# A change to a kernel

A Trainium2 kernel in raw Bass. Each change is traced through the code before it is run; then its result is given, and at the end why.

## The inputs

From the reference program:

~~~python
D_MODEL = 1024
BATCH = 1
SEQ = 512
DEPTH = 2
DEC_BATCH = 8
DEC_SEQ = 1
PAST_LEN = 4096
PAGE_SIZE = 128
N_A_LAYERS = DEPTH // 2
N_B_LAYERS = DEPTH - N_A_LAYERS
N_DENSE = (DEPTH + 1) // 2
N_MOE = DEPTH // 2
DN_HEADS = 6
DN_DK = 128
DN_DV = 128
DN_QK_DIM = DN_HEADS * DN_DK
DN_V_DIM = DN_HEADS * DN_DV
CONV_W = 4
CONV_DIM = 2 * DN_QK_DIM + DN_V_DIM
CHUNK = 64
MLA_HEADS = 6
Q_LORA = 384
KV_LORA = 256
QK_NOPE = 128
QK_ROPE = 64
V_HEAD = 128
ROPE_THETA = 10000.0
Q_BLOCK = 128
MLA_SCALE = (QK_NOPE + QK_ROPE) ** -0.5
N_MEM = 256
MEM_HEADS = 4
MEM_HD = 64
MEM_DIM = MEM_HEADS * MEM_HD
MIX_WIDTH = DN_V_DIM + MEM_DIM
IN_A = CONV_DIM + DN_V_DIM + 2 * DN_HEADS + MEM_DIM
IN_B = Q_LORA + MEM_DIM
D_FF = 2816
N_EXPERTS = 8
TOP_K = 2
D_FF_E = 1408
EPS = 1e-6
kernel_name = "yoco_gdn_mla_memory_decoder_step"
F32 = jnp.float32
~~~

The reference program's inputs, by name, type and shape:

~~~text
x_prompt: float32 [1, 512, 1024]
x_sample: float32 [8, 1, 1024]
cache_mem_k: float32 [2, 8, 256, 4, 64]
cache_mem_v: float32 [2, 8, 256, 4, 64]
cache_ckv: float32 [320, 128, 256]
cache_kpe: float32 [320, 128, 64]
state_delta: float32 [1, 8, 6, 128, 128]
state_conv: float32 [1, 8, 3, 2304]
page_table: int32 [8, 32]
mem_prompt: float32 [1, 256, 1024]
g_mix: float32 [2, 1024]
g_ffn: float32 [2, 1024]
g_final: float32 [1024]
w_in_a: float32 [1, 1024, 3340]
conv_w: float32 [1, 4, 2304]
a_log: float32 [1, 6]
dt_bias: float32 [1, 6]
g_onorm: float32 [1, 128]
w_in_b: float32 [1, 1024, 640]
g_qlora: float32 [1, 384]
w_q_b: float32 [1, 384, 1152]
g_kv: float32 [1024]
w_kv_a: float32 [1024, 320]
g_ckv: float32 [256]
w_uk: float32 [256, 6, 128]
w_uv: float32 [256, 6, 128]
g_mem: float32 [2, 1024]
w_mem_kv: float32 [2, 1024, 512]
w_out: float32 [2, 1024, 1024]
w_gate: float32 [1, 1024, 2816]
w_up: float32 [1, 1024, 2816]
w_down: float32 [1, 2816, 1024]
w_router: float32 [1, 1024, 8]
we_gate: float32 [1, 8, 1024, 1408]
we_up: float32 [1, 8, 1024, 1408]
we_down: float32 [1, 8, 1408, 1024]
~~~

## The kernel

This version passes the check below. Parts that the changes do not touch are left out, as marked.

~~~python
from contextlib import ExitStack
import concourse.bass as bass
from concourse import mybir
F32 = mybir.dt.float32
F32R = mybir.dt.float32r
U8 = mybir.dt.uint8
I32 = mybir.dt.int32
ALU = mybir.AluOpType
ACT = mybir.ActivationFunctionType
X = mybir.AxisListType.X
P = 128
D = 1024
KT = D // P
S = 512
NB = 8
T = S + NB
HALF = T // 2
HALVES = [(0, HALF), (HALF, T)]
# ... lines 19 to 25 left out
MEM = 256
# ... lines 27 to 32 left out
QHP = KV + ROPE
FE = 1408
FB = FE // P
DENSE_PARTS = 2
NE = 8
PAGES = 32
GP = 8
# ... lines 40 to 43 left out
TSLOTS = 4
QB = 32
# ... lines 46 to 50 left out
GC = GP * QB
WS = 11
DS = 4
DENSE_WS = 8
GU_HIGH, D_HIGH = WS - DENSE_WS, 2
DENSE_USES = [len(range(s, 2 * FB, DENSE_WS)) for s in range(WS)]
# ... lines 57 to 62 stand in the diff
EX_LOADS = 2 * EX_PAIRS + 1
EX_AHEAD = 4
# ... lines 65 to 75 left out
NORM_MIX0, NORM_FFN0, NORM_KV, NORM_MIX1, NORM_FFN1, NORM_FINAL = range(6)
# ... lines 77 to 87 left out
def build(nc, a, o):
    (y_prompt, y_sample, p_delta, p_conv, p_ckv, p_kpe, p_mem_k, p_mem_v, s_delta, s_conv, s_ckv, s_kpe) = o
    with ExitStack() as ctx:
# ... lines 91 to 97 left out
        def rounded(name, shape, over, at=0):
            return nc.alloc_sbuf_tensor_at(name, [P] + list(shape), F32R, offset=base[over] + at)[:]
# ... lines 100 to 103 left out
        hT = fixed("hT", [P, KT, T])
        w_ring = fixed("w_ring", [P, WS, KT, P])
# ... lines 106 to 172 left out
        npass, upto1, upto2, first = bit(NE), bit(4 + NE), bit(4 + NE), bit(NE)
# ... lines 174 to 181 left out
        arena = fixed("arena", [P, arena_bytes // 4])
        def place(at, *shape):
            n = 1
            for s in shape:
                n *= s
            assert at % 4 == 0 and at + 4 * n <= arena_bytes, (at, shape)
            v = arena[:, at // 4:at // 4 + n]
            if len(shape) == 2:
                v = v.rearrange("p (a b) -> p a b", a=shape[0])
            if len(shape) == 3:
                v = v.rearrange("p (a b c) -> p a b c", a=shape[0], b=shape[1])
            return v, at + 4 * n
# ... lines 194 to 215 left out
        cout, _ = place(q, 2, 512)
        EG, q = place(q, S)
        DT, q = place(q, S)
        t1, _ = place(q, S)
# ... lines 220 to 226 left out
        Vb0, _ = place(q, NB, 2, MEM)
# ... lines 228 to 231 left out
        def placed(name, q, *shape):
            _, end = place(q, *shape)
            return rounded(name, shape, "arena", q), end
# ... lines 235 to 237 left out
        hL = rounded("hL", [KT, T], "hT")
        d_high, q = placed("d_high", q, D_HIGH, FB * P)
        sg, q = place(q, 2, T)
        down_sum, q = place(q, 2, HALF)
        assert q <= D_RING
        square0, _ = place(0, KT, T)
# ... lines 244 to 250 stand in the diff
        back, _ = place(q, 10, D)
        htok, _ = place(q, 5, D)
        eact, q = placed("eact", q, FB, 2, SLOTS)
        eh, q = placed("eh", q, KT, 2, SLOTS)
# ... lines 255 to 279 left out
        wuk, q = place(q, 2, H * P)
        assert q - after_mq1 >= 4 * (TSLOTS - 1) * GP * QHP
        wuv, q = place(q, 2, H * P)
# ... lines 283 to 285 left out
        mla0 = q
# ... lines 287 to 290 left out
        sq1, q = place(q, 3, T)
# ... lines 292 to 298 stand in the diff
        vtok, q = place(q, NT, H * P)
        Pa, q = place(q, NT, S)
        PTa, q = place(q, NT, S)
        page_slots, after_pages = place(mla0, PSLOTS - NG, GP * QHP)
        q = after_pages
        turned_last, after_pages = place(q, GP * QHP)
        turned3, _ = place(after_mq1, TSLOTS - 1, GP * QHP)
        turned = [turned3[:, k, :] for k in range(TSLOTS - 1)] + [turned_last]
        fourfold, _ = place(0, 4, 4 * QB)
# ... lines 308 to 337 left out
        w_loaded = [sem(f"w_loaded{i}") for i in range(WS)]
        w_used = [sem(f"w_used{i}") for i in range(WS)]
# ... lines 340 to 350 left out
        wkv_in = sem("wkv_in")
# ... lines 352 to 356 left out
        h_ready = sem("h_ready")
# ... lines 358 to 408 left out
        pexpT_ready = sem("pexpT_ready")
# ... lines 410 to 416 left out
        high = sem("high")
        split = sem("split")
        h_high = sem("h_high")
        h_split = sem("h_split")
# ... lines 421 to 459 left out
        w_uses = [0] * WS
# ... lines 461 to 466 stand in the diff
            n = uses[b]
            uses[b] += 1
            if n:
                pe.wait_ge(bank_free[b], n)
            if signal is None:
                fulls[b] += 1
                signal = bank_full[b], fulls[b]
            result[key] = (b, n) + signal
            return bank[b]
# ... lines 476 to 479 left out
        def filled(eng, key):
            b, _, s, v = result[key]
# ... lines 482 to 485 left out
        def freed(eng, key):
            b, n, _, _ = result[key]
            eng.wait_ge(bank_free[b], n + 1)
        def weights_block(pe, key, rhs, spans, before=None):
            s = w_turn[0] % WS
            w_turn[0] += 1
            n = w_uses[s]
            w_uses[s] += 1
            w_order.append((key, s, n))
            pe.wait_ge(w_loaded[s], 16 * (n + 1))
            out = [claim(pe, (key, i), (w_used[s], n + 1)) for i in range(len(spans))]
            for kt in range(KT):
                if before is not None:
                    before(kt)
                for i, (lo, hi) in enumerate(spans):
# ... lines 501 to 506 stand in the diff
            i = m - 2 * FB
            return d_ring[:, i % DS], d_low[:, i % DS], d_high[:, i % D_HIGH]
        def block_used(eng, e, m, back=0):
            f0, w0, d0 = loops["dense"]
            if m < 2 * FB:
                s = m % DENSE_WS
                eng.wait_ge(w_used[s], e * DENSE_USES[s] + w0[s] + m // DENSE_WS + 1 - back * DENSE_USES[s])
# ... lines 514 to 516 left out
        def last_in(ring, m):
            first, total = (0, 2 * FB) if m < 2 * FB else (2 * FB, KT)
# ... lines 519 to 523 left out
        def expert_parts(m):
            if m < 2 * FB:
                j, half = gu_load(m)
                raw_pair, low_pair = gu_slots[j % EX_SLOTS]
                top = ex_high[m % EX_HIGH][:, 0:KT * P].rearrange("p (k c) -> p k c", k=KT)
            else:
                j, half = divmod(m - 2 * FB, 2)
                raw_pair, low_pair = down_slots[j % EX_DOWN]
                top = ex_high[m % EX_HIGH].rearrange("p (k c) -> p k c", k=FB)
            c = slice(half * P, (half + 1) * P)
            return raw_pair[:, :, c], low_pair[:, :, c], top
        def expert_loaded(eng, p, m):
            w0, d0, _ = loops["ex_loads"]
            if m < 2 * FB:
                j, _ = gu_load(m)
# ... lines 539 to 541 left out
                eng.wait_ge(w_loaded[s], p * 16 * (EX_USES[s] + single) + 16 * w0[s] + arrived)
# ... lines 543 to 545 left out
        def expert_done(eng, p, m, back=0):
            eng.wait_ge(high_free, p * BLOCKS + (EX_HIGH + m + 1 - back * BLOCKS))
# ... lines 548 to 553 stand in the diff
                        g = kt % 4
                        mm = pe.matmul(bank_of((key, hf))[g * QB:(g + 1) * QB, 0:HALF], weights[:, kt, :], src[:, kt, lo:hi],
# ... lines 556 to 558 left out
            def lane_sums(key, weights, src, wait_for):
# ... lines 560 to 564 left out
            def square_pair(i, src, kt0, nth):
                pe.wait_ge(sq_done, nth + kt0 + 2)
                lane_pair(("part", i), ones[:, 0:QB].unsqueeze(1).to_broadcast([P, KT, QB]), src, kt0)
            def stream_parts(i, before):
                lane_sums(("part", i), ones[:, 0:QB].unsqueeze(1).to_broadcast([P, KT, QB]), hT,
                          lambda kt: pe.wait_ge(sq_done, before + kt + 1))
            def stream_total(i, at=(None, None)):
                for hf, (lo, hi) in enumerate(HALVES):
                    freed(pe, (("part", i), hf))
                    b = claim(pe, ("ssq", i, hf), pinned=at[hf])
                    pe.matmul(b[:, 0:HALF], ones, rstd[:, lo:hi], start=True, stop=True).then_inc(full(("ssq", i, hf)), 1)
# ... lines 576 to 578 left out
            def norm_sum(i, nth, ktiles, src):
                pe.wait_ge(sq_done, nth)
# ... lines 581 to 909 left out
            def head_spread(h):
                for hf, (lo, hi) in enumerate(HALVES):
                    pe.wait_ge(on_root, hf + 1)
# ... lines 913 to 929 stand in the diff
                per = [8] * 4 + [7] * 4
                for b in (4, 5):
                    f0[b] += 1
                for e in range(parts):
# ... lines 934 to 946 stand in the diff
                                stream_total(NORM_FFN0, (4, 5))
                            mm = product([bank[(2 * k + hf) % 8][:, 0:HALF] for hf in range(2)], low[:, kt, :], top[:, kt, :],
                                         [hL[:, kt, lo:hi] for lo, hi in HALVES], [hH[:, kt, lo:hi] for lo, hi in HALVES],
                                         kt == 0, kt == KT - 1)
                        mm.then_inc(w_used[s], 1)
# ... lines 952 to 958 stand in the diff
                        for f in range(FB):
                            c = slice(f * P, (f + 1) * P)
                            mm = product([bank[(4 * FB + 2 * i + hf) % 8][:, 0:HALF] for hf in range(2)], low[:, c], top[:, c],
                                         [actL[:, f, lo:hi] for lo, hi in HALVES], [actH[:, f, lo:hi] for lo, hi in HALVES],
                                         f == 0, f == FB - 1)
                        mm.then_inc(d_used[i % DS], 1)
                for b in range(8):
                    uses[b] += parts * per[b]
                for s in range(WS):
# ... lines 968 to 973 stand in the diff
            mem_queries(0)
# ... lines 975 to 1010 left out
            for blk in range(KT):
                weights_block(pe, ("o", 0, blk), hT, HALVES, mixed if blk == 0 else None)
# ... lines 1013 to 1015 left out
            while w_turn[0] % WS:
# ... lines 1017 to 1023 stand in the diff
                    for kt0 in range(0, KT, 2):
                        square_pair(NORM_KV, square1, kt0, 2 * KT)
# ... lines 1026 to 1035 stand in the diff
            for hf, (lo, hi) in enumerate(HALVES):
                b = claim(pe, ("kper", hf))
                pe.matmul(b[:, 0:HALF], rotT, raw[:, 2, lo:hi], start=True, stop=True).then_inc(full(("kper", hf)), 1)
# ... lines 1039 to 1056 left out
            for j in range(3):
# ... lines 1058 to 1063 left out
                for hf, (lo, hi) in enumerate(HALVES):
                    freed(pe, ("qp", j, hf))
                    b = claim(pe, ("qpr", j, hf))
                    pe.matmul(b[:, 0:HALF], rotT, sq1[:, j, lo:hi], start=True, stop=True).then_inc(full(("qpr", j, hf)), 1)
            pe.wait_ge(wkv_in, 32)
# ... lines 1069 to 1160 left out
            for c in range(CHUNKS + 2):
# ... lines 1162 to 1168 left out
                for blk in range(CB + RB):
# ... lines 1170 to 1178 left out
                        largest_spread(c - 1)
                    if c >= 3 and c % 2 and blk == 7:
# ... lines 1181 to 1191 stand in the diff
                            mm.then_inc(groups_used, 1)
            lanes[0] = 8
# ... lines 1194 to 1213 left out
            def lane_parts(kt0):
                square_pair(NORM_FFN1, square2, kt0, 3 * KT + 5)
                pe.wait_ge(h_ready, 4 * KT + kt0 + 2)
# ... lines 1217 to 1258 left out
            pe.wait_ge(bank_free[7], uses[7])
# ... lines 1260 to 1266 stand in the diff
            def expert_product(out, low, top, x, first, last, slot_used):
                if first:
                    pe.matmul(out[:, 0:2 * SLOTS], top, x.rearrange("p a b -> p (a b)"), start=True, stop=False)
                mm = pe.matmul(out[:, 0:SLOTS], low, x[:, 0, :], start=False, stop=False)
                if slot_used is not None:
# ... lines 1272 to 1276 left out
            with pe.Fori(0, PASSES) as p:
                with pe.If(p < n_passes):
                    for m in range(2 * FB):
# ... lines 1280 to 1282 left out
                        _, low, top = expert_parts(m)
                        pe.wait_ge(split, p * BLOCKS + split0 + m + 1)
# ... lines 1285 to 1300 left out
                    for i in range(KT):
                        bk = 4 + i % 2
                        j, half = divmod(i, 2)
                        _, low, top = expert_parts(2 * FB + i)
                        pe.wait_ge(split, p * BLOCKS + split0 + 2 * FB + i + 1)
# ... lines 1306 to 1315 left out
        def _(dve):
            steps = [0]
            def link(ins):
# ... lines 1319 to 1324 stand in the diff
                    link(dve.reciprocal(rstd, rstd))
                for kt in range(KT):
                    dve.scalar_tensor_tensor(out=hT[:, kt, :], in0=xT[:, kt, :], scalar=gains[:, kt, GAIN[g]:GAIN[g] + 1],
                                             in1=rstd, op0=ALU.mult, op1=ALU.mult).then_inc(h_ready, 1)
# ... lines 1329 to 1353 left out
            dve.wait_ge(table_in, 16 * GP)
# ... lines 1355 to 1520 left out
            def mem_norm(l, m):
                Pm = mem_bufs[l][0]
                for j in range(2):
# ... lines 1524 to 1526 left out
                    for i in range(2):
                        p = Pm[m % 2][2 * j + i]
                        ins = dve.tensor_scalar(p, p, msum[:, m, j, i:i + 1], None, ALU.mult)
                    ins.then_inc(ms_norm, 1)
            def mem_keys(l, n):
                _, _, Kb, prod, _ = mem_bufs[l]
# ... lines 1533 to 1549 left out
            def mem_sample_out(l):
                key = ("mos", l)
                b = filled(dve, key)
                for odd in range(2):
                    r = slice(odd * MD, odd * MD + MD)
                    v = b[r, 0:4 * NB].rearrange("p (n j c) -> p j n c", n=NB, j=2)
                    for j in range(2):
                        ins = dve.tensor_copy(hT[r, H + j, S:T], v[:, j, :, odd])
                ins.then_inc(free(key), 1)
# ... lines 1559 to 1580 left out
            def head_norm(h):
                for hf, (lo, hi) in enumerate(HALVES):
                    key = ("onr", h, hf)
                    b = filled(dve, key)
                    dve.tensor_tensor(hT[:, h, lo:hi], hT[:, h, lo:hi], b[:, 0:HALF], ALU.mult).then_inc(free(key), 1)
                freed(dve, ("onr", h, 1))
                freed(dve, ("onr", h, 0))
                dve.engine_nop().then_inc(on_done, 1)
# ... lines 1589 to 1595 stand in the diff
                lo, hi = HALVES[hf]
# ... lines 1597 to 1603 stand in the diff
                per = [8] * 4 + [7] * 4
                for e in range(parts):
                    for m in range(BLOCKS):
                        if e * BLOCKS + m + SPLIT_AHEAD < parts * BLOCKS:
                            low_part(e * BLOCKS + m + SPLIT_AHEAD)
# ... lines 1609 to 1627 left out
                        if m >= 2 * FB:
                            i = m - 2 * FB
                            for hf, (lo, hi) in enumerate(HALVES):
                                j = 4 * FB + 2 * i + hf
                                block_used(dve, e, m)
                                dve.tensor_tensor(down_sum[:, hf, :], bank[j % 8][:, 0:HALF], rstd[:, lo:hi], ALU.mult)\
                                   .then_inc(bank_free[j % 8], 1)
                            for hf, (lo, hi) in enumerate(HALVES):
                                j = 4 * FB + 2 * i + hf
                                dve.wait_ge(bank_free[j % 8], e * per[j % 8] + f0[j % 8] + j // 8 + 1)
                                ins = dve.tensor_tensor(xT[:, i, lo:hi], xT[:, i, lo:hi], down_sum[:, hf, :], ALU.add)
# ... lines 1639 to 1644 stand in the diff
                    dve.wait_ge(bank_free[b], parts * per[b] + f0[b])
            dve.wait_ge(small_in, 112)
# ... lines 1647 to 1681 left out
                if KT - 3 <= blk < KT - 1:
                    low_part(blk - (KT - 3))
# ... lines 1684 to 1698 stand in the diff
                    dve.tensor_tensor(dst, b[:, 0:HALF], rstd[:, lo:hi], ALU.mult).then_inc(free((("b", blk), hf)), 1)
            freed(dve, ("ssq", "ckv", 1))
            link(dve.reciprocal(rstd2, rstd2))
            for j in range(2):
                dve.scalar_tensor_tensor(out=ckvT[:, j, :], in0=raw[:, j, :], scalar=g_ck[:, j:j + 1], in1=rstd2,
                                         op0=ALU.mult, op1=ALU.mult)
            dve.wait_ge(tables_in, 32)
            def rotate(dst, src, keys, signal):
                for hf, (lo, hi) in enumerate(HALVES):
                    b = filled(dve, keys[hf])
                    dve.tensor_tensor(rot[:, lo:hi], b[:, 0:HALF], cs[:, 1, lo:hi], ALU.mult).then_inc(free(keys[hf]), 1)
# ... lines 1710 to 1777 left out
            def turn_rope(G):
# ... lines 1779 to 1781 left out
                _, kpe = page_slot(G)
                dve.transpose(turned[G % TSLOTS][:, GP * KV:GP * QHP], kpe)
            def turn_part(G, part):
                at = slice(part * GP * KV // 2, (part + 1) * GP * KV // 2)
                ckv, _ = page_slot(G)
                ins = dve.transpose(turned[G % TSLOTS][:, at], ckv[:, at])
# ... lines 1788 to 1793 left out
            for c in range(CHUNKS + 2):
# ... lines 1795 to 1825 left out
                if 1 <= c <= CHUNKS:
                    b = filled(dve, ("pmB", v))
                    if v % 2:
                        dve.tensor_tensor(exn2[:, n % 2, :], own[:, n * H:(n + 1) * H], b[:, 2:2 + H], ALU.subtract)
# ... lines 1830 to 1833 left out
                    turn_part(2 * c + 2, 1)
# ... lines 1835 to 1841 stand in the diff
                    turn_part(2 * c + 3, 0)
                    turn_part(2 * c + 3, 1)
                if c >= 3 and c % 2:
# ... lines 1845 to 1850 left out
                    for ct in range(2):
                        ins = dve.scalar_tensor_tensor(out=otmp[:, ct, :], in0=exn, scalar=ownv[:, ct, done:done + 1],
                                                       in1=bp[:, ct * H:(ct + 1) * H], op0=ALU.mult, op1=ALU.add)
                    ins.then_inc(free(("pvT", done)), 1)
                    freed(dve, ("pvT", done))
                    for ct in range(2):
                        ins = dve.tensor_tensor(olat[:, ct, done:H * NB:NB], otmp[:, ct, :], tot, ALU.mult)
                    ins.then_inc(olat_ready, 1)
                    dve.wait_ge(olat_ready, done + 1)
            b = filled(dve, "ov")
            dve.tensor_copy(hT[:, 0:H, S:T], b[:, 0:H * NB].rearrange("p (h n) -> p h n", h=H)).then_inc(free("ov"), 1)
# ... lines 1862 to 1869 left out
            dve.memset(rtok, 1.0).then_inc(h_ready, 1)
# ... lines 1871 to 1873 left out
            dve.reciprocal(rtok, rtok).then_inc(h_ready, 1)
            dve.wait_ge(h_ready, 5 * KT + 2)
# ... lines 1876 to 1881 left out
            dve.tensor_tensor(lg, lg, over(lgm), ALU.subtract).then_inc(routed, 1)
# ... lines 1883 to 1911 left out
            dve.tensor_tensor(place_of, b[:, 0:5 * NE].rearrange("p (a b) -> p a b", a=5),
                              first.unsqueeze(1).to_broadcast([P, 5, NE]), ALU.add).then_inc(free("upto"), 1)
# ... lines 1914 to 1923 left out
            dve.tensor_copy(table[0:1], tabf[0:1]).then_inc(routed, 1)
# ... lines 1925 to 1934 stand in the diff
                   .then_inc(free(("hx", g)), 1)
# ... lines 1936 to 1943 left out
            with dve.Fori(0, PASSES) as p:
                with dve.If(p < n_passes):
                    def low_part(m):
                        raw_block, low, top = expert_parts(m)
                        dve.wait_ge(high, p * BLOCKS + split0 + m + 1)
                        dve.tensor_tensor(low, raw_block, top.bitcast(F32), ALU.subtract).then_inc(split, 1)
# ... lines 1950 to 1957 left out
                    for f in range(FB):
# ... lines 1959 to 1964 left out
                        dve.tensor_reduce(up_sum[f % 2], halves_of(bank[bu]), X, ALU.add).then_inc(bank_free[bu], 1)
# ... lines 1966 to 1972 stand in the diff
                        if g == 1:
# ... lines 1974 to 1998 left out
        def _(act):
            steps = [0]
            def link(ins):
                steps[0] += 1
                ins.then_inc(act_step, 1)
                act.wait_ge(act_step, steps[0])
# ... lines 2005 to 2010 stand in the diff
                    act.activation(hT[:, kt, :], xT[:, kt, :], ACT.Square).then_inc(sq_done, 1)
            def rms(i, n, to=rstd):
                for hf, (lo, hi) in enumerate(HALVES):
                    b = filled(act, ("ssq", i, hf))
                    act.activation(to[:, lo:hi], b[:, 0:HALF], ACT.Sqrt, bias=epst[:, 0:1], scale=1.0 / n)\
                       .then_inc(free(("ssq", i, hf)), 1)
            def parts(key):
                for hf, (lo, hi) in enumerate(HALVES):
                    copy((key, hf), rstd[:, lo:hi])
            def stream_rms(i):
                parts(("part", i))
                rms(i, QB * D)
# ... lines 2023 to 2027 left out
            act.activation(memss, memss, ACT.Sqrt, bias=epst[:, 0:1], scale=1.0 / D).then_inc(mem_sq, 1)
            freed(act, "xTs")
            squares(lambda kt: None)
            for l in range(2):
# ... lines 2032 to 2035 left out
                for t in range(2):
                    b = filled(act, ("mtok", l, t))
                    act.activation(mkt[:, l, t, :], b[:, 0:MEM], ACT.Copy)
                    act.activation(memv[:, l, t, :], b[:, MEM:2 * MEM], ACT.Copy).then_inc(free(("mtok", l, t)), 1)
                if l == 0:
                    rms(NORM_MIX0, QB * D)
            act.wait_ge(h_ready, KT)
# ... lines 2043 to 2164 left out
            def mem_exps(l, m):
                Pm = mem_bufs[l][0]
                for j in range(2):
# ... lines 2168 to 2171 left out
                    for i in range(2):
                        ins = act.activation(Pm[m % 2][2 * j + i], b[:, i * MEM:(i + 1) * MEM], ACT.Exp,
# ... lines 2174 to 2204 left out
            def high_part(n):
                f0, w0, d0 = loops["dense"]
                e, m = divmod(n, BLOCKS)
                raw_block, _, top = block_parts(m)
                if m < 2 * FB:
                    s = m % DENSE_WS
                    act.wait_ge(w_loaded[s], e * 16 * DENSE_USES[s] + 16 * (w0[s] + m // DENSE_WS + 1))
# ... lines 2212 to 2214 left out
                last, back = last_in(GU_HIGH if m < 2 * FB else D_HIGH, m)
                block_used(act, e, last, back)
                if n < GU_HIGH:
                    s = DENSE_WS + (n + 1) % GU_HIGH
                    act.wait_ge(w_used[s], w0[s])
                act.activation(top, raw_block, ACT.Copy).then_inc(high, 1)
            def dense_mixer(name, parts):
                f0, w0, d0 = loops[name]
                per = [8] * 4 + [7] * 4
                for e in range(parts):
                    for m in range(BLOCKS):
                        if e * BLOCKS + m + SPLIT_AHEAD < parts * BLOCKS:
                            high_part(e * BLOCKS + m + SPLIT_AHEAD)
                        if e == 0 and m == 0:
                            rms(NORM_FFN0, QB * D)
                        if m < 2 * FB and m % 2 == 0:
                            f = m // 2
                            for hf, (lo, hi) in enumerate(HALVES):
                                j = 4 * f + hf
# ... lines 2234 to 2240 stand in the diff
            freed(act, ("ds", H - 1, NT - 1))
            for h in range(H):
                act.activation(sqb[:, h, :], hT[:, h, :], ACT.Square).then_inc(on_sq, 1)
            mem_queries(0)
            mem_exps(0, 0)
            for hf, (lo, hi) in enumerate(HALVES):
# ... lines 2247 to 2261 left out
            for kt in range(KT):
# ... lines 2263 to 2265 left out
                act.wait_ge(h_ready, KT + kt + 1)
                act.activation(hH[:, kt, :], stream0[:, kt, :], ACT.Copy).then_inc(h_high, 1)
                if KT - 3 <= kt < KT - 1:
# ... lines 2269 to 2278 stand in the diff
                act.activation(sq1[:, j, :], qlr[:, j, :], ACT.Square).then_inc(sq_done, 1)
            act.wait_ge(kv_ready, 1)
            rms("ql", QL, rstd2)
            for h in range(H):
                for hf, (lo, hi) in enumerate(HALVES):
# ... lines 2284 to 2305 left out
            for c in range(CHUNKS):
# ... lines 2307 to 2322 left out
                for half in range(2):
                    for a in range(QUAD):
# ... lines 2325 to 2331 stand in the diff
                        filled(act, ("pvT", n - 2))
# ... lines 2333 to 2340 left out
            act.wait_ge(h_ready, 5 * KT + 1)
            b = filled(act, "rt")
            act.activation(rtok[:, 0:NT], b[:, SS_AT:SS_AT + 2 * NT:2], ACT.Sqrt, bias=epst[:, 0:1], scale=1.0 / (QB * D))
            act.activation(rtok[0:NB, NT:NT + 1], b[0:NB, SS_AT + 2 * NT:SS_AT + 2 * NT + 1], ACT.Sqrt, bias=epst[0:NB, 0:1],
                           scale=1.0 / (QB * D)).then_inc(sq_done, 1)
# ... lines 2346 to 2348 left out
            act.wait_ge(h_ready, 5 * KT + 2)
# ... lines 2350 to 2356 left out
            for g in range(4):
                b = filled(act, ("hx", g))
                act.activation(ehH[:, 2 * g:2 * g + 2, :], b[:, 0:2 * SLOTS].rearrange("p (a b) -> p a b", a=2), ACT.Copy).then_inc(h_high, 1)
            f0, w0, d0 = loops["experts"]
# ... lines 2361 to 2363 left out
            def rows_of_block(p, i, back=0):
                act.wait_ge(yx, p * KT + (KT + i + 1 - back * KT))
                act.activation(yrow[0:ROWS, :, i * P:(i + 1) * P],
                               bank[6 + i % 2][0:ROWS, 0:2 * P].rearrange("p (a b) -> p a b", a=2),
                               ACT.Copy).then_inc(bank_free[6 + i % 2], 1)
            with act.Fori(0, PASSES) as p:
                with act.If(p < n_passes):
                    def high_part(m):
                        raw_block, _, top = expert_parts(m)
                        expert_loaded(act, p, m)
                        act.wait_ge(high_free, p * BLOCKS + m + 1)
                        act.activation(top, raw_block, ACT.Copy).then_inc(high, 1)
# ... lines 2376 to 2597 left out
        def _(sp):
            def load(dst, src, signal):
                sp.dma_start(dst, src).then_inc(signal, 16)
# ... lines 2601 to 2660 left out
            for h in range(H):
                s = loops["state_slots"][h]
                sp.wait_ge(w_used[s], loops["ring_before"][s])
# ... lines 2664 to 2676 left out
            def dense_mixer(name, parts, wg, wu, wd):
                f0, w0, d0 = loops[name]
                with sp.Fori(0, parts) as e:
                    for k in range(2 * FB):
                        s = k % DENSE_WS
                        sp.wait_ge(w_used[s], e * DENSE_USES[s] + w0[s] + k // DENSE_WS)
# ... lines 2683 to 2700 left out
            weights([("ckv", i) for i in range(3)] + [("b", i) for i in range(5)])
            sp.wait_ge(d_used[DS - 1], loops["dense"][2][DS - 1] + 2 * DENSE_PARTS)
            filled(sp, (("part", NORM_KV), 1))
            load(cs, a["const_rope"].rearrange("p (a t) -> p a t", a=2), tables_in)
            wq = a["w_q_b"][0].rearrange("(k p) (h c) -> p k h c", p=P, h=H)
# ... lines 2706 to 2716 stand in the diff
            filled(sp, ("mos", 1))
            for i in range(KT):
                k = ((i + 1) * KT * P - 1) // (GP * QHP)
# ... lines 2720 to 2725 left out
            w0, d0, _ = loops["ex_loads"]
            sp.wait_ge(spread, 160)
            for s in range(WS):
                sp.wait_ge(w_used[s], w0[s])
            sp.wait_ge(routed, 4)
            n_passes = sp.value_load(table[0:1, PASSES:PASSES + 1], min_val=1, max_val=PASSES)
            with sp.Fori(0, PASSES) as p:
                with sp.If(p < n_passes):
# ... lines 2734 to 2736 left out
                    for j in range(EX_LOADS):
                        s, r = j % EX_SLOTS, j // EX_SLOTS
                        sp.wait_ge(w_used[s], p * EX_USES[s] + w0[s] + r)
                        dst, _ = gu_slots[s]
# ... lines 2741 to 2760 left out
_OUTS = [(1, S, D), (NB, 1, D), (1, 1, H, HD, HD), (1, 1, CW - 1, CONV), (1, S, KV), (1, S, ROPE),
# ... lines 2762 to 2804 left out
    outs = [nc.dram_tensor(f"out_{i}", s, F32, kind="ExternalOutput").ap() for i, s in enumerate(_OUTS)]
# ... lines 2806 to 2808 left out
~~~

## The check

Each version is built for the chip and then run in the instruction-level simulator with its race detector on. The run must end, and the outputs must be finite and agree with the reference within bounds. A version can fail by a data race, a semaphore race, a deadlock, NaN or inf, wrong values, a read of memory that it has not written, or a refusal by the build. The simulator fills memory that was never written with NaN and refuses most reads of bytes that still belong to an earlier tile. The race detector takes semaphore waits and drains, with what follows from them, as order. Queue order serves between TensorE's matmuls and transposes, except in the row-tile case below; on another engine it does not order a compute instruction's write after an earlier compute instruction's read, whatever the distance. It also counts as data races, when nothing orders them, two engines on one PSUM bank and 32-partition quadrant, reads included; two matmuls from different row tiles of one tiling mode into one bank and quadrant; and two Pool instructions in which different Q7 cores both read or both write the same 16 partitions, the cores being counted from each operand's start partition. A wait on an engine's compute instruction covers its earlier compute instructions. Most reads of SBUF or PSUM bytes last written under another tensor's name are refused, padding included.

## Change 1, to the kernel above

~~~diff
--- before.py
+++ after.py
@@ -57,6 +57,9 @@
 DENSE_USES[DENSE_WS:] = [0] * GU_HIGH
 BLOCKS = 2 * FB + KT
 SPLIT_AHEAD = 2
+SPLIT_DENSE, PARTS_DENSE = 0, 0
+SPLIT_B, PARTS_B = 60, 8
+SPLIT_EX, PARTS_EX = 68, 24
 EXPERT_USES = [6, 5, 6, 5, 4, 4, 6, 6]
 EX_SLOTS, EX_DOWN, EX_HIGH, EX_OUT = 5, 4, 5, 4
 EX_PAIRS = FB // 2
@@ -244,7 +247,7 @@
         stream0, _ = place(FB * T * 4, KT, T)
         square1, _ = place(2 * FB * T * 4, KT, T)
         gu_high = rounded("gu_high", [GU_HIGH, KT, P], "w_ring", DENSE_WS * KT * P * 4)
-        w_low = rounded("w_low", [DENSE_WS, KT, P], "w_ring")
+        w_low = rounded("w_low", [WS, KT, P], "w_ring")
         d_low = rounded("d_low", [DS, FB * P], "arena", D_RING)
         xtok2, q = place(0, 5, D)
         gfin, q = place(q, D)
@@ -292,7 +295,11 @@
         rot, q = place(q, T)
         qlr, q = place(q, 3, T)
         rstd2, _ = place(q, T)
-        stream1, _ = place(10400, KT, T)
+        stream1, after_stream1 = place(10400, KT, T)
+        kvH = rounded("kvH", [KT, T], "w_ring", (DENSE_WS - 2) * KT * P * 4)
+        bH, q1 = placed("bH", after_stream1, KT, T)
+        bL = rounded("bL", [KT, T], "arena", 10400)
+        assert q1 <= mla0
         square2, _ = place(0, KT, T)
         stream2, _ = place(mla0, KT, T)
         knT, q = place(mla0, H, S)
@@ -461,6 +468,9 @@
         w_turn = [0]
         w_order = []
         loops = {}
+        split_at = []
+        loops["split_skip"] = 0
+        top_user = {}
         def claim(pe, key, signal=None, pinned=None):
             b = turn[0] % lanes[0] if pinned is None else pinned
             turn[0] += pinned is None
@@ -501,6 +511,9 @@
                     mm = pe.matmul(out[i][:, 0:hi - lo], w_ring[:, s, kt, :], rhs[:, kt, lo:hi],
                                    start=(kt == 0), stop=(kt == KT - 1))
             mm.then_inc(w_used[s], 1)
+        def split_parts(n):
+            s, _, t, _ = split_at[n]
+            return w_ring[:, s], w_low[:, s], w_low[:, t]
         def block_parts(m):
             if m < 2 * FB:
                 return w_ring[:, m % DENSE_WS], w_low[:, m % DENSE_WS], gu_high[:, (m + 1) % GU_HIGH]
@@ -548,6 +561,41 @@
         block = ctx.enter_context(nc.Block())
         @block.tensor
         def _(pe):
+            def product(outs, w_low, w_high, x_lows, x_highs, first, last):
+                for out, x in zip(outs, x_highs):
+                    pe.matmul(out, w_high, x, start=first, stop=False)
+                for out, x in zip(outs, x_lows):
+                    pe.matmul(out, w_high, x, start=False, stop=False)
+                for out, x in zip(outs, x_highs):
+                    mm = pe.matmul(out, w_low, x, start=False, stop=last)
+                return mm
+            def split_block(key, s, t, x_high, x_low, ready=None, late_ready=None):
+                n, u = len(split_at), w_uses[s]
+                w_uses[s] += 1
+                w_order.append((key, s, u))
+                split_at.append((s, u, t, top_user.get(t)))
+                top_user[t] = s, u
+                low, top = w_low[:, s], w_low[:, t]
+                pe.wait_ge(split, n + 1 + loops["split_skip"])
+                outs = [claim(pe, (key, i), (w_used[s], u + 1))[:, 0:HALF] for i in range(2)]
+                for kt in range(KT):
+                    if ready is not None:
+                        ready(kt)
+                    highs = [x_high[:, kt, lo:hi] for lo, hi in HALVES]
+                    lows = [x_low[:, kt, lo:hi] for lo, hi in HALVES]
+                    if late_ready is None:
+                        mm = product(outs, low[:, kt, :], top[:, kt, :], lows, highs, kt == 0, kt == KT - 1)
+                    else:
+                        for out, x in zip(outs, highs):
+                            pe.matmul(out, top[:, kt, :], x, start=(kt == 0), stop=False)
+                        for out, x in zip(outs, highs):
+                            pe.matmul(out, low[:, kt, :], x, start=False, stop=False)
+                if late_ready is not None:
+                    for kt in range(KT):
+                        late_ready(kt)
+                        for out, (lo, hi) in zip(outs, HALVES):
+                            mm = pe.matmul(out, top[:, kt, :], x_low[:, kt, lo:hi], start=False, stop=(kt == KT - 1))
+                mm.then_inc(w_used[s], 1)
             def lane_pair(key, weights, src, kt0):
                 for hf, (lo, hi) in enumerate(HALVES):
                     for kt in (kt0, kt0 + 1):
@@ -913,17 +961,6 @@
                     b = claim(pe, ("onr", h, hf))
                     pe.matmul(b[:, 0:HALF], sel[0:H, h, :], nrow[0:H, lo:hi], start=True, stop=True)\
                       .then_inc(full(("onr", h, hf)), 1)
-            def mixer_out(l):
-                for blk in range(KT):
-                    weights_block(pe, ("o", l, blk), hT, HALVES)
-            def product(outs, w_low, w_high, x_lows, x_highs, first, last):
-                for out, x in zip(outs, x_highs):
-                    pe.matmul(out, w_high, x, start=first, stop=False)
-                for out, x in zip(outs, x_lows):
-                    pe.matmul(out, w_high, x, start=False, stop=False)
-                for out, x in zip(outs, x_highs):
-                    mm = pe.matmul(out, w_low, x, start=False, stop=last)
-                return mm
             def dense_mixer(name, parts):
                 f0, w0, d0 = loops[name] = (list(uses), list(w_uses), [2 * loops["parts"] + 1] * DS)
                 assert w_turn[0] % WS == 0
@@ -934,13 +971,13 @@
                     for k in range(2 * FB):
                         s = k % DENSE_WS
                         _, low, top = block_parts(k)
-                        pe.wait_ge(split, e * BLOCKS + k + 1)
+                        pe.wait_ge(split, SPLIT_DENSE + e * BLOCKS + k + 1)
                         for hf in range(2):
                             j = 2 * k + hf
                             pe.wait_ge(bank_free[j % 8], e * per[j % 8] + f0[j % 8] + j // 8)
                         for kt in range(KT):
                             if e == 0 and k == 0:
-                                pe.wait_ge(h_split, kt + 1)
+                                pe.wait_ge(h_split, PARTS_DENSE + kt + 1)
                             if e == 0 and (k, kt) == (0, 4):
                                 square_pair(NORM_FFN0, square0, KT - 2, KT)
                             if e == 0 and (k, kt) == (1, 1):
@@ -952,7 +989,7 @@
                     pe.wait_ge(act_split, e * 2 * FB + 2 * FB + 1)
                     for i in range(KT):
                         _, low, top = block_parts(2 * FB + i)
-                        pe.wait_ge(split, e * BLOCKS + 2 * FB + i + 1)
+                        pe.wait_ge(split, SPLIT_DENSE + e * BLOCKS + 2 * FB + i + 1)
                         for hf in range(2):
                             j = 4 * FB + 2 * i + hf
                             pe.wait_ge(bank_free[j % 8], e * per[j % 8] + f0[j % 8] + j // 8)
@@ -968,6 +1005,7 @@
                     w_uses[s] += DENSE_USES[s] * parts
                 turn[0] = 0
                 loops["parts"] += parts
+                loops["split_skip"] = parts * BLOCKS
             loops["parts"] = 0
             loops["act0"] = 2 * FB * DENSE_PARTS + 1
             loops["gates0"] = 2 * FB * DENSE_PARTS
@@ -1017,7 +1055,7 @@
                 w_turn[0] += 1
             dense_mixer("dense", DENSE_PARTS)
             def kv_stream(kt):
-                pe.wait_ge(h_ready, 2 * KT + kt + 1)
+                pe.wait_ge(h_split, PARTS_B + kt + 1)
                 if kt == 5:
                     for hf in range(2):
                         claim(pe, (("part", NORM_KV), hf))
@@ -1026,10 +1064,12 @@
             def kv_total(kt):
                 if kt == 3:
                     stream_total(NORM_KV)
+            top_user.clear()
             for blk in range(3):
-                weights_block(pe, ("ckv", blk), hT, HALVES, (kv_stream, kv_total, None)[blk])
+                split_block(("ckv", blk), blk % 4, 4 + blk % 2, kvH, hL, (kv_stream, kv_total, None)[blk])
             for blk in range(5):
-                weights_block(pe, ("b", blk), stream1, HALVES, (lambda kt: pe.wait_ge(h_ready, 3 * KT + kt + 1)) if blk == 0 else None)
+                split_block(("b", blk), (3 + blk) % 4, 4 + (3 + blk) % 2, bH, bL,
+                            (lambda kt: pe.wait_ge(h_split, PARTS_B + KT + kt + 1)) if blk == 0 else None)
             loops["projected"] = list(w_uses)
             norm_sum("ckv", 3 * KT + 2, 2, sq1)
             freed(pe, (("ckv", 2), 1))
@@ -1181,11 +1221,12 @@
                         sample_sums((c - 3) // 2)
                 if 1 <= c <= CHUNKS:
                     v = c - 1
-                    pe.wait_ge(pexpT_ready, v + 1)
                     pv = claim(pe, ("pv", v), (groups_used, 2 * v + 2), pinned=6 + v % 2)
                     for i in range(2 * GP):
                         values, _ = page_slot(2 * v + i // GP)
                         t, g = i % GP, i % 4
+                        if t == 0:
+                            pe.wait_ge(pexpT_ready, 2 * v + i // GP + 1)
                         mm = pe.matmul(pv[g * QB:(g + 1) * QB, 0:KV], pexpT[:, v % 2, i * QB:(i + 1) * QB],
                                        values[:, t * KV:(t + 1) * KV], start=(i < 4), stop=(i >= 2 * GP - 4))
                         if t == GP - 1:
@@ -1260,7 +1301,7 @@
             f0 = list(uses)
             loops["experts"] = f0, None, None
             loops["ex_loads"] = list(w_uses), [2 * loops["parts"] + 1] * DS, loops["parts"] * BLOCKS
-            split0 = loops["parts"] * BLOCKS
+            split0 = SPLIT_EX
             per = EXPERT_USES
             pe.wait_ge(routed, 4)
             n_passes = pe.value_load(table[0:1, PASSES:PASSES + 1], min_val=1, max_val=PASSES)
@@ -1319,6 +1360,13 @@
                 steps[0] += 1
                 ins.then_inc(dve_step, 1)
                 dve.wait_ge(dve_step, steps[0])
+            def weights_low(n, skip=0):
+                raw_block, low, top = split_parts(n)
+                dve.wait_ge(high, skip + n + 1)
+                dve.tensor_tensor(low, raw_block, top.bitcast(F32), ALU.subtract).then_inc(split, 1)
+            def stream_low(low, src, top, nth):
+                dve.wait_ge(h_high, nth + 1)
+                dve.tensor_tensor(low, src, top.bitcast(F32), ALU.subtract).then_inc(h_split, 1)
             def norm(i, g, nth, new=True):
                 if new:
                     freed(dve, ("ssq", i, 1))
@@ -1589,7 +1637,7 @@
             def to_stream(dst, kt, g):
                 dve.tensor_scalar(dst[:, kt, :], xT[:, kt, :], gains[:, kt, GAIN[g]:GAIN[g] + 1], None, ALU.mult).then_inc(h_ready, 1)
             def low_stream(kt):
-                dve.wait_ge(h_high, kt + 1)
+                dve.wait_ge(h_high, PARTS_DENSE + kt + 1)
                 dve.tensor_tensor(hL[:, kt, :], stream0[:, kt, :], hH[:, kt, :].bitcast(F32), ALU.subtract).then_inc(h_split, 1)
             def add_to_stream(key, blk, hf):
                 b = filled(dve, key)
@@ -1597,7 +1645,7 @@
                 dve.tensor_tensor(xT[:, blk, lo:hi], xT[:, blk, lo:hi], b[:, 0:HALF], ALU.add).then_inc(free(key), 1)
             def low_part(n):
                 raw_block, low, top = block_parts(n % BLOCKS)
-                dve.wait_ge(high, n + 1)
+                dve.wait_ge(high, SPLIT_DENSE + n + 1)
                 dve.tensor_tensor(low, raw_block, top.bitcast(F32), ALU.subtract).then_inc(split, 1)
             def dense_mixer(name, parts):
                 f0, w0, d0 = loops[name]
@@ -1639,6 +1687,10 @@
                             link(ins)
                             if e == parts - 1:
                                 to_stream(hT, i, NORM_KV)
+                                if i:
+                                    stream_low(hL[:, i - 1, :], hT[:, i - 1, :], kvH[:, i - 1, :], PARTS_B + i - 1)
+                                if i == KT - 1:
+                                    weights_low(0, 2 * BLOCKS)
                 for b in range(4, 8):
                     dve.wait_ge(bank_free[b], parts * per[b] + f0[b])
                 for b in range(4):
@@ -1684,15 +1736,23 @@
             for kt in range(1, KT):
                 low_stream(kt)
             dense_mixer("dense", DENSE_PARTS)
+            stream_low(hL[:, KT - 1, :], hT[:, KT - 1, :], kvH[:, KT - 1, :], PARTS_B + KT - 1)
+            weights_low(0 + 1, 2 * BLOCKS)
             for kt in range(KT):
                 to_stream(stream1, kt, NORM_MIX1)
             freed(dve, ("ssq", NORM_KV, 1))
             link(dve.reciprocal(rstd, rstd))
+            weights_low(0 + 2, 2 * BLOCKS)
+            for kt in range(KT):
+                stream_low(bL[:, kt, :], stream1[:, kt, :], bH[:, kt, :], PARTS_B + KT + kt)
             for blk in range(3):
+                weights_low(0 + 3 + blk, 2 * BLOCKS)
                 for hf, (lo, hi) in enumerate(HALVES):
                     b = filled(dve, (("ckv", blk), hf))
                     dve.tensor_tensor(raw[:, blk, lo:hi], b[:, 0:HALF], rstd[:, lo:hi], ALU.mult).then_inc(free((("ckv", blk), hf)), 1)
             for blk in range(5):
+                if blk < 2:
+                    weights_low(0 + 6 + blk, 2 * BLOCKS)
                 for hf, (lo, hi) in enumerate(HALVES):
                     b = filled(dve, (("b", blk), hf))
                     dst = qlr[:, blk, lo:hi] if blk < 3 else mq1[:, blk - 3, lo:hi]
@@ -1835,7 +1895,7 @@
                 if 1 <= c <= CHUNKS:
                     freed(dve, ("sc", v))
                     if v >= 2:
-                        dve.wait_ge(pexpT_ready, v - 1)
+                        dve.wait_ge(pexpT_ready, 2 * (v - 1))
                     dve.transpose(pturn[0:TWO, v % 2, :], pexp[0:TWO, v % 2, 0:GC]).then_inc(probs_turned, 1)
                 if 2 * c + 3 < GROUPS:
                     turn_rope(2 * c + 3)
@@ -1925,10 +1985,10 @@
             dve.wait_ge(routed, 4)
             n_passes = dve.value_load(table[0:1, PASSES:PASSES + 1], min_val=1, max_val=PASSES)
             f0, _, _ = loops["experts"]
-            split0 = loops["parts"] * BLOCKS
+            split0 = SPLIT_EX
             per = EXPERT_USES
             for g in range(4):
-                dve.wait_ge(h_high, KT + g + 1)
+                dve.wait_ge(h_high, PARTS_EX + g + 1)
                 b = filled(dve, ("hx", g))
                 dve.tensor_tensor(ehL[:, 2 * g:2 * g + 2, :], b[:, 0:2 * SLOTS].rearrange("p (a b) -> p a b", a=2),
                                   ehH[:, 2 * g:2 * g + 2, :].bitcast(F32), ALU.subtract)\
@@ -1966,7 +2026,7 @@
                         if f < FB - 1:
                             low_part(2 * f + 1 + EX_AHEAD)
                     for g in range(4):
-                        dve.wait_ge(h_high, p * 4 + KT + 4 + g + 1)
+                        dve.wait_ge(h_high, p * 4 + PARTS_EX + 4 + g + 1)
                         dve.tensor_tensor(ehL[:, 2 * g:2 * g + 2, :], bank[6 + g % 2][:, 0:2 * SLOTS].rearrange("p (a b) -> p a b", a=2),
                                           ehH[:, 2 * g:2 * g + 2, :].bitcast(F32), ALU.subtract)\
                            .then_inc(bank_free[6 + g % 2], 1)
@@ -2005,6 +2065,15 @@
             def copy(key, dst, src=None, func=ACT.Copy, scale=1.0):
                 b = filled(act, key)
                 act.activation(dst, b[:, 0:dst.free_size()] if src is None else src(b), func, scale=scale).then_inc(free(key), 1)
+            def weights_high(n):
+                s, u, _, before = split_at[n]
+                raw_block, _, top = split_parts(n)
+                act.wait_ge(w_loaded[s], 16 * (u + 1))
+                if before is not None:
+                    act.wait_ge(w_used[before[0]], before[1] + 1)
+                act.activation(top, raw_block, ACT.Copy).then_inc(high, 1)
+            def stream_high(top, src):
+                act.activation(top, src, ACT.Copy).then_inc(h_high, 1)
             def squares(ready):
                 for kt in range(KT):
                     ready(kt)
@@ -2234,7 +2303,15 @@
                                 act.wait_ge(bank_free[j % 8], e * per[j % 8] + f0[j % 8] + j // 8 + 1)
                                 act.activation(sg[:, f % 2, lo:hi], sg[:, f % 2, lo:hi], ACT.Silu).then_inc(gate_silu, 1)
                         if m >= 2 * FB and e == parts - 1:
-                            square_of(square1, m - 2 * FB, 2 * KT)
+                            i = m - 2 * FB
+                            if i == 0:
+                                for s in range(DENSE_WS):
+                                    act.wait_ge(w_used[s], w0[s] + parts * DENSE_USES[s])
+                            if i == KT - 2:
+                                weights_high(0)
+                                weights_high(0 + 1)
+                            square_of(square1, i, 2 * KT)
+                            stream_high(kvH[:, i, :], hT[:, i, :])
             def square_of(dst, kt, nth):
                 act.wait_ge(h_ready, nth + kt + 1)
                 act.activation(dst[:, kt, :], xT[:, kt, :], ACT.Square).then_inc(sq_done, 1)
@@ -2269,10 +2346,19 @@
                     high_part(kt - (KT - 3))
             parts(("part", NORM_FFN0))
             dense_mixer("dense", DENSE_PARTS)
-            stream_rms(NORM_KV)
+            parts(("part", NORM_KV))
+            for kt in range(KT):
+                if kt == KT // 2:
+                    rms(NORM_KV, QB * D)
+                act.wait_ge(h_ready, 3 * KT + kt + 1)
+                stream_high(bH[:, kt, :], stream1[:, kt, :])
+            weights_high(0 + 2)
+            weights_high(0 + 3)
             freed(act, (("ckv", 1), 1))
             for j in range(2):
                 act.activation(sq1[:, j, :], raw[:, j, :], ACT.Square).then_inc(sq_done, 1)
+            for j in range(4, KT):
+                weights_high(0 + j)
             rms("ckv", KV, rstd2)
             freed(act, (("b", 2), 1))
             for j in range(3):
@@ -2325,7 +2411,7 @@
                         src = pturn[half * QB:(half + 1) * QB, c % 2, :].rearrange("k (t a h) -> k t a h", t=GP, a=QUAD)[:, :, a, :]
                         dst = pexpT[a * QB:(a + 1) * QB, c % 2, half * GC:(half + 1) * GC].rearrange("k (t j) -> k t j", t=GP)[:, :, 0:HS]
                         ins = act.activation(dst, src, ACT.Copy)
-                ins.then_inc(pexpT_ready, 1)
+                    ins.then_inc(pexpT_ready, 1)
                 if c % 2:
                     act.wait_ge(pexp_ready, n + 1)
                     if n >= 2:
@@ -2706,11 +2792,11 @@
             for kt in range(3):
                 load(wqn[:, kt, :].rearrange("p (h c) -> p h c", h=H), wq[:, kt, :, 0:HD], wq_in)
                 load(wqp[:, kt, :].rearrange("p (h c) -> p h c", h=H), wq[:, kt, :, HD:QH], wq_in)
-            load(wuk, a["w_uk"].rearrange("(k p) h c -> p k (h c)", p=P), wkv_in)
-            load(wuv, a["w_uv"].rearrange("(k p) h c -> p k (h c)", p=P), wkv_in)
             for s in range(WS):
                 if loops["projected"][s]:
                     sp.wait_ge(w_used[s], loops["projected"][s])
+            load(wuk, a["w_uk"].rearrange("(k p) h c -> p k (h c)", p=P), wkv_in)
+            load(wuv, a["w_uv"].rearrange("(k p) h c -> p k (h c)", p=P), wkv_in)
             memory_keys(1)
             filled(sp, ("ao", H - 1))
             memory_values(1)
~~~

### Trace

1. Hunks in order.
- Constants: SPLIT_B=60, PARTS_B=8, SPLIT_EX=68, PARTS_EX=24.
- `w_low` grows to WS slots.
- New `kvH` (over w_ring slot 6 on), `bH` (arena, after stream1) and `bL` (over stream1).
- New `split_at`, `split_skip`, `top_user`, `split_parts`.
- PE: `split_block`; `product` moved up; `mixer_out` removed; the ckv and b projections go through `split_block`.
- pv: the `pexpT_ready` wait is now per half, and ACT increments per half.
- DVE: `weights_low` and `stream_low` inside and after the dense mixer and in the ckv and b loops; expert offsets changed.
- ACT: `weights_high` and `stream_high`, in the last dense part and after it.
- SP: the wuk and wuv loads move behind the `projected` waits.

2. Constants. BLOCKS = 22+8 = 30, so the dense mixer leaves `split` and `high` at 60. The eight split blocks add 8, giving 68 = SPLIT_EX. `h_high` and `h_split` stand at 8 after dense, and kvH and bH add 16, giving 24 = PARTS_EX. These agree.

3. Space. kvH starts at 6*4096 = 24576 and is 8*520*4 = 16640 bytes long, ending at 41216, below 11*4096 = 45056. stream1 covers 10400 to 27040 and bH 27040 to 43680, with an assert against mla0. Where wqn, wqp, cs and raw lie is left out, so overlap of those with bH is not decided here.

4. Slots. The calls give, for n = 0..7, s = n%4 and t = 4+n%2: ckv has (0,4), (1,5), (2,4); b has (3,5), (0,4), (1,5), (2,4), (3,5). `before` for n=2 is block 0's use of slot 4, and for n=3 block 1's use of slot 5. Each top is rewritten only after `w_used` of its last reader.

5. Is kvH written over live gate/up weights? At i=0 of the last part, ACT waits `w_used[s]` for all eight dense slots up to `w0[s] + parts * DENSE_USES[s]`. PE's matmuls complete in program order, so the gu_high slots are finished too. That wait is the closing line.

6. hL lies over hT. In the last dense part DVE writes hT[i]; ACT waits h_ready for 2*KT+i+1 inside `square_of`, then writes kvH[i] and raises h_high. DVE waits h_high at PARTS_B+i-1+1 before `stream_low` replaces hT[i-1]. The in-place write follows ACT's read, and PE waits h_split 8+kt+1. Ordered.

7. First split blocks. At i = KT-2 = 6 ACT runs `weights_high(0)` and `weights_high(1)`, so high becomes 61 and 62. DVE at i=7 runs `weights_low(0, 60)`, waiting for 61. After dense it does the last stream_low, then `weights_low(1)`, waiting for 62. PE's blocks 0 and 1 wait split 61 and 62. Both can proceed.

8. ACT after dense. `parts` needs PE block 0. The loop then writes bH[0..3], and `rms(NORM_KV)` needs PE's `stream_total` in block 1 at kt=3, which step 7 allows. bH[4..7] follow. h_ready 3*KT+kt+1 comes from DVE's to_stream of stream1, which waits for nothing of these. Next come `weights_high(0 + 2)` and `weights_high(0 + 3)`, whose `before` waits are blocks 0 and 1; high reaches 64. Then comes `freed(act, (("ckv", 1), 1))`.

9. DVE after dense. After the reciprocal, `weights_low(0 + 2, 2 * BLOCKS)` waits high 63, which is met. The eight stream_low calls on bL wait h_high 17..24, also met. Next is the loop `for blk in range(3): weights_low(0 + 3 + blk, 2 * BLOCKS)`, with the bank evacuation after it in each trip:
- blk=0: weights_low(3) waits high 64, met. ckv block 0 is evacuated and its banks are freed.
- blk=1: weights_low(4) waits `high` >= 60+4+1 = 65. The evacuation of ckv block 1 stands behind this wait.
- blk=2 would ask for 66.

10. Who gives the 65th increment? On ACT, `weights_high(4)` is the first trip of `for j in range(4, KT)`. That loop stands after `freed(act, (("ckv", 1), 1))` and the two sq1 squares. `freed` is `eng.wait_ge(bank_free[b], n + 1)` on the bank of ckv block 1, second half. After dense the turn is 0: block 0 takes banks 0 and 1, the part sums 2 and 3, and block 1 takes 4 and 5. So the wait is on bank_free[5]. Its (n+1)th increment is `.then_inc(free((("ckv", blk), hf)), 1)` on DVE at blk=1, hf=1, after `weights_low(4)` in DVE's stream.

11. Can anything else satisfy either wait? Increments of `high` by this point: 60 dense, two at i=6, two after bH, 64 in all; the expert increments come later on ACT. For bank 5 no later claimant can pass its own bank_free wait and have a reader free it before this use is freed. PE is no help: its block 2 (split 63) and b block 0 (split 64) can run, then b block 1 waits split 65, which needs weights_low(4). So DVE waits on ACT for high 65, and ACT waits on DVE for bank_free[5]. No timing in the streams avoids this cycle.

12. Remaining places. pexpT_ready now counts 2 per chunk. PE waits 2v+1 and 2v+2 at the start of each half, and all four row groups a of a half are written before its increment. DVE's reuse wait `2 * (v - 1)` covers both halves of chunk v-2. wuk and wuv now load after w_used reaches projected for slots 0..3, past PE's last read of bH. Whether hidden code still calls `mixer_out` is not shown.

13. Weighing. The arithmetic of counts, slots and aliases holds where it is printed. The circular wait between DVE's `weights_low(4)` and ACT's `freed(("ckv", 1), 1)` is met on every schedule, before the b projections finish. Any overlap of hidden buffers with bH would be only possible, not certain. The forecast is a deadlock.

Verdict before the run: it deadlocks (chance of passing: 3 in 100).

### Result

The version deadlocked.

~~~text
DeadlockException: Deadlock detected!
simulate(): machine quiescent with 20 timeline(s) still parked — deadlock:
  core 0 I-10609: parked on SemWait { wait: SyncWait { sync_type: semaphore, id: 223, ant_name: Some("high"), wait_mode: sem_ge_imm, wait_value: Some(65), wait_reg: None }, receive_overhead_ns: 7 }
  core 0 I-13357: parked on SemWait { wait: SyncWait { sync_type: semaphore, id: 113, ant_name: Some("bank_free5"), wait_mode: sem_ge_imm, wait_value: Some(65), wait_reg: None }, receive_overhead_ns: 8 }
[cut]
~~~

## Trying a fix

Step 10 found this fault: the `high` wait for 65 is DVE's `weights_low(4)` (60+4+1), and the `bank_free5` wait, also 65, is ACT's `freed(act, (("ckv", 1), 1))`. A repair can let DVE evacuate ckv block 1 before it waits for `weights_high(4)`; swapping the order inside DVE's loop supplies that.

~~~diff
--- before.py
+++ after.py
@@ -1747,8 +1747,8 @@
                 stream_low(bL[:, kt, :], stream1[:, kt, :], bH[:, kt, :], PARTS_B + KT + kt)
             for blk in range(3):
-                weights_low(0 + 3 + blk, 2 * BLOCKS)
                 for hf, (lo, hi) in enumerate(HALVES):
                     b = filled(dve, (("ckv", blk), hf))
                     dve.tensor_tensor(raw[:, blk, lo:hi], b[:, 0:HALF], rstd[:, lo:hi], ALU.mult).then_inc(free((("ckv", blk), hf)), 1)
+                weights_low(0 + 3 + blk, 2 * BLOCKS)
             for blk in range(5):
                 if blk < 2:
~~~

DVE frees bank 5 before asking for `high` 65, so ACT reaches `weights_high(4)`. That call needs PE's ckv block 2, whose split 63 and banks 0 and 1 are already supplied. The later pairs also advance: blocks 3 to 6 release the tops for 5 to 7, and the counts stay at 68. The patch adds no storage. The remaining risk is a hidden overlap with `bH` that the deadlock masked; it weighs moderately. Chance of passing: 85 in 100.

The patched version passed the check.

The pass confirms that the reordered DVE loop ends the deadlock and that nothing behind it fails the check; the patched version was not run on a chip. It cures the fault and keeps the change. `weights_low(3)` and `weights_low(5)` also move, which this cycle did not require, and lose their place ahead of the evacuations. "blocks 3 to 6 release the tops for 5 to 7" is false: blocks 3 to 5 do. The printed code shows no further place to mend.

## Why change 1 failed

The deciding rule comes from the code: each stream reaches its next instruction only after its `wait_ge` is met. Before the change, `weights_block` waited for `w_loaded` from SP, and neither ACT nor DVE made weight parts here, so the evacuations waited for nothing from ACT's later stream. The Trainium skill's "Debugging Trainium Hangs" lists unsatisfiable semaphore waits as a cause of hangs, so a chip would hang as well (not run).

The trace in hindsight. The forecast was right, and by the real cause. Steps 9, 10 and 11 decided it, and the message confirms both waits. Step 3 left open the overlap of `bH` with buffers whose lines are left out, and step 12 left open hidden calls of `mixer_out`. The pass of the patched version, which keeps `bH` where it was and `mixer_out` removed, shows that no hidden call of `mixer_out` is reached when the kernel is built, and that no overlap of `bH` trips the check; the overlap was not tried on a chip.

To carry over. When a change interleaves a split producer chain (ACT high part, DVE low part) with PSUM evacuation, write out both engines' streams and check that no wait stands ahead of a release which the other engine must have before it can give the increment waited for.
